# A change to a kernel

A Trainium2 kernel in raw Bass. Each change is traced through the code before it is run; then its result is given, and at the end why.

## The inputs

From the reference program:

~~~python
D_MODEL = 1024
BATCH = 1
SEQ = 256
DEPTH = 2
N_A = DEPTH // 2
N_B = DEPTH - N_A
PLE_DIM = 256
EPS = 1e-6
NEG = -1e30
BIG = 1e30
RET_HEADS = D_MODEL // 256
RET_QK_DIM = D_MODEL // RET_HEADS
RET_V_DIM = 2 * RET_QK_DIM
RET_QK_W = RET_HEADS * RET_QK_DIM
RET_V_W = RET_HEADS * RET_V_DIM
RET_CHUNK = 128
ROPE_BASE = 10000.0
NSA_DK = 128
NSA_DV = 128
NSA_W = 2 * D_MODEL
NSA_HEADS = NSA_W // NSA_DV
NSA_GROUPS = 4
NSA_HPG = NSA_HEADS // NSA_GROUPS
NSA_KV_W = NSA_GROUPS * NSA_DK
CMP_LEN = 32
CMP_STRIDE = 16
CMP_HIDDEN = 256
SEL_BLOCK = 64
N_SEL = 16
WIN = 512
Q_BLOCK = 128
DEPTH_2 = 1
CHUNK = 128
A_GROUPS = 8
A_GROUP_DIM = D_MODEL // A_GROUPS
A_WIDTH = A_GROUPS * A_GROUP_DIM
B_HEADS = 8
B_QK_DIM = 64
B_V_DIM = 2 * B_QK_DIM
B_QK_WIDTH = B_HEADS * 2 * B_QK_DIM
B_WIDTH = B_HEADS * B_V_DIM
ROPE_THETA = 10000.0
LN_EPS = 1e-5
RMS_EPS = 1e-5
DEEPNORM_ALPHA = (2 * DEPTH_2) ** 0.25
DEEPNORM_BETA = (8 * DEPTH_2) ** -0.25
IN_WIDTH = sum(IN_SIZES)
def setup_inputs(seed=0):
    out = dict(first_inputs(seed))
    for name, value in second_inputs(seed + 1).items():
        if name != "x":
            out[name + "_2"] = value
    return out
def setup_inputs(seed=0):
    import zlib
    import numpy as np
    out = dict(_drawn_inputs(seed))
    spreads = {}
    factors = {'ret_norm': 3.101,
     'ret_gn': 6.519,
     'kv_norm': 8.0,
     'cmp_pe_k': 8.0,
     'cmp_pe_v': 26.574,
     'nsa_norm': 8.0,
     'ple_norm': 24.772,
     'final_norm': 3.001,
     'a_ln_g_2': 8.0,
     'a_ln_b_2': 45.459,
     'a_b_s_2': 8.0,
     'b_lam_q1_2': 3.611,
     'b_lam_k1_2': 8.0,
     'b_lam_q2_2': 64.0,
     'b_lam_k2_2': 64.0,
     'b_subln_g_2': 31.88}
    for name, (base, spread) in spreads.items():
        noise = np.random.default_rng([zlib.crc32(name.encode()), seed]).standard_normal(out[name].shape)
        drawn = base * np.exp(spread * noise) if base else spread * noise
        out[name] = __import__('jax').numpy.asarray(drawn.astype(out[name].dtype))
    for name, factor in factors.items():
        out[name] = (out[name] * factor).astype(out[name].dtype)
    return out
~~~

## The kernel

This version passes the check below. Parts that the changes do not touch are left out, as marked.

~~~python
from contextlib import ExitStack
import numpy as np
import concourse.bass as bass
from concourse import mybir
F32 = mybir.dt.float32
F32R = mybir.dt.float32r
I32 = mybir.dt.int32
ALU = mybir.AluOpType
ACT = mybir.ActivationFunctionType
AX_X = mybir.AxisListType.X
P = 128
D = 1024
T = 256
MT = T // P
KD = D // P
PLE = 256
EPS = 1e-6
NEG = -1e30
RH, RQK, RV = 4, 256, 512
NH, NG, HPG, DK = 16, 4, 4, 128
NSA_W = NH * DK
CMP_LEN, CMP_STRIDE, CMP_HID = 32, 16, 256
NCMP = (T - CMP_LEN) // CMP_STRIDE + 1
# ... lines 24 to 30 left out
NSA_SCALE = float(DK) ** -0.5
BH, BQK, BV = 8, 64, 128
B_SCALE = float(BQK) ** -0.5
AG = 8
EPS2 = 1e-5
LAM_INIT = 0.2
ALPHA = float(2 ** 0.25)
RAW_SLOTS = 3
SPLIT_SLOTS = 4
# ... lines 40 to 46 stand in the diff
    part = np.arange(P)
    cols = {}
    cols["ident"] = np.eye(P, dtype=f)
    causal = np.where(part[None, :] <= part[:, None], 0.0, NEG).astype(f)
    cols["causal"] = np.concatenate([np.zeros((P, P), f), causal], axis=1)
    cols["upper"] = (part[:, None] <= part[None, :]).astype(f)
# ... lines 53 to 60 left out
    half = RQK // 2
    inv_r = (f(10000.0) ** (-np.arange(half, dtype=f) / f(half))).astype(f)
# ... lines 63 to 76 left out
COLUMNS = {"ple0": KD, "kv": KD, "nsa": KD, "ple1": KD, "fin": KD, "ret_gn": RH * RV // P,
           "sub_ln": 1, "pe_k": CMP_LEN, "pe_v": CMP_LEN, "a_bs": AG}
class Plan:
# ... lines 80 to 93 left out
    def half(self, name, i, part, rows=False):
# ... lines 95 to 155 left out
    def ahead(self, upto, most=AHEAD):
# ... lines 157 to 164 left out
FIRST_CUTS = (0, 1, 2, 4, 6, 8)
# ... lines 166 to 215 left out
def tensor_order(plan):
    r, m = plan.run, plan.misc
    def norm(n, pairs=range(4)):
# ... lines 219 to 284 left out
    for g in range(NG):
# ... lines 286 to 301 left out
        plan.half(fill[3][0], fill[3][1], 1)
# ... lines 303 to 306 left out
    plan.half("nsa_out1", 3, 0)
    norm("ple1", (0, 1))
    plan.half("nsa_out1", 3, 1)
# ... lines 310 to 346 left out
    for h in range(BH):
        m("D", h, 0)
        m("D", h, 1)
# ... lines 350 to 365 left out
    plan.half("wb1", 1, 0)
    m("mT", 0)
    m("mT", 1)
    plan.half("wb1", 1, 1)
    r("wo0", [0])
    m("mT", 2)
    m("mT", 3)
    r("wo1", [0])
    for part in range(MT):
# ... lines 375 to 381 stand in the diff
        o += [("onT", h, 0), ("onT", h, 1)]
    o += [("norm", "ple0", j) for j in range(4)] + [("p", 1)]
    o += [("rows", m, half) for m in range(MT) for half in range(2)] + [("cmp", "k"), ("norm", "nsa", 0), ("norm", "nsa", 1)]
    o += [("cmp", "v"), ("norm", "nsa", 2), ("norm", "nsa", 3)]
    for g in range(NG):
        o += [("PV", g, 0), ("PV", g, 1)]
    o += [("p", 2)]
    o += [("norm", "ple1", j) for j in range(4)]
    o += [("norm", "fin", j) for j in range(4)]
    o += [(n, j) for n in ("yaT", "obT", "mT") for j in range(4)]
# ... lines 392 to 404 stand in the diff
        return ("norm", "nsa", 2 + half)
    if name in ("kc", "vc", "ks", "vs", "kw", "vw"):
        return ("rows", 1, half)
    if name.startswith("ret_out"):
        return ("onT", i, 1)
    if name.startswith("nsa_out"):
# ... lines 411 to 415 left out
    if name.startswith("wa"):
        return ("yaT", two)
    if name.startswith("wb"):
        return ("obT", two)
    if name.startswith("wo"):
        return ("mT", two)
    return ("norm", "fin", two)
def build(nc, w, consts, ret_consts, out):
# ... lines 424 to 426 left out
    plan.slots(plan.chunk_no[("ks", 1)], plan.upto[("T", NG - 1, 1, HPG - 1)] + AHEAD)
    plan.raws()
    xt_no = xt_order()
    with ExitStack() as ctx:
# ... lines 431 to 437 left out
        xhi = {s: sb(f"xhi{s}", [P, KD, T], F32R) for s in "ABC"}
        xlo = {s: sb(f"xlo{s}", [P, KD, T], F32R) for s in "ABC"}
# ... lines 440 to 442 left out
        h = sb("h", [P, MT, D])
# ... lines 444 to 446 left out
        head = sb("head", [P, P + KD])
        cbuf = sb("cbuf", [P, sum(const_w[k] for k in CONST_ORDER + list(COLUMNS))])
        cv, at = {"ident": head[:, 0:P], "ret": head[:, P:P + KD]}, 0
        for k in CONST_ORDER + list(COLUMNS):
            cv[k] = cbuf[:, at:at + const_w[k]]
            at += const_w[k]
        ident = cv["ident"]
        gains = sb("gains", [P, 2, D])
        gain = [gains[:, i] for i in range(2)]
# ... lines 456 to 458 left out
        rstd = sb("rstd", [P, MT])
# ... lines 460 to 467 left out
        def carve(name, n, shape=None, start=None):
            a = here[0] if start is None else start
            here[0] = a + n
            assert here[0] <= ARENA, (name, here[0])
# ... lines 472 to 558 left out
        first_in = [sem(f"first_in{i}") for i in range(len(FIRST_CUTS) - 1)]
# ... lines 560 to 562 left out
        misc_full = [sem(f"misc_full{i}") for i in range(MISC)]
        operand_hi_done = sem("operand_hi_done")
        operand_ready = sem("operand_ready")
        x_in = [sem(f"x_in{i}") for i in range(MT)]
        const_in = sem("const_in")
        head_in = sem("head_in")
# ... lines 569 to 575 left out
        gain_in = [sem(f"gain_in{i}") for i in range(2)]
# ... lines 577 to 626 left out
        first_rows_out = sem("first_rows_out")
        rows_out = sem("rows_out")
        power_set = sem("power_set")
        hid_zero = sem("hid_zero")
        centred = sem("centred")
        scaled = sem("scaled")
# ... lines 633 to 646 left out
        misc_all = ctx.enter_context(nc.psum_tensor("misc", [P, MISC, HALF], F32))
        mps = [misc_all[:, i] for i in range(MISC)]
        shift = plan.misc_no[("S", 0, 0, 0)] % 2
        def bank(*name):
            return mps[(plan.misc_no[name] - shift) % MISC]
        def two_banks(*name):
            i = (plan.misc_no[name] - shift) % MISC
            assert i % 2 == 0
            return misc_all[:, i:i + 2]
        def misc_wait(eng, *name):
            i = plan.misc_no[name]
            eng.wait_ge(misc_full[i % MISC], i // MISC + 1)
# ... lines 659 to 669 left out
        freed, roots_done = {}, {}
        def signal(semaphore):
            count = [0]
            def on(ins):
                count[0] += 1
                ins.then_inc(semaphore, 1)
                return semaphore, count[0]
            return on
        NORMS = ["ret", "ple0", "kv", "ple1", "fin"]
        ones = gains[:, 0, 0:P]
        def scores_of(hd, mp, qt):
            at_ = mp * P if qt == 0 else 2 * P + mp * T
            return pd[hd % 2][:, at_:at_ + (qt + 1) * P]
        block = ctx.enter_context(nc.Block())
        broadcast = {"fin": (w["final_norm"].unsqueeze(0), 0), "a_g": (w["a_ln_g_2"], 1), "a_b": (w["a_ln_b_2"], 0),
                     "ln_g": (w["ln_g_2"], 1), "ln_b": (w["ln_b_2"], 0)}
        def raw_part(c):
            i, at, _ = plan.raw[c]
            return raw[i][:, at:at + len(plan.chunks[c][2]) * plan.chunks[c][3]]
        def raw_sem(c):
            return first_in[c] if c < len(first_in) else raw_in[plan.raw[c][0]]
        def cmp_x(half):
            return (xhi, xlo)[half]["A"][:].rearrange("p k t -> p (k t)").rearrange("p (l c) -> p l c", c=P)
        @block.sync
        def _(sp):
            for m in range(MT):
                sp.dma_start(h[:, m], w["x"][0, m * P:m * P + P]).then_inc(x_in[m], 16)
            for c, (key, src, ks, width, *_) in enumerate(plan.chunks):
                if plan.raw_before[c] is not None:
                    sp.wait_ge(lo_done, plan.raw_before[c] + 1)
                n = len(ks) * width
                sp.dma_start(raw_part(c).rearrange("p (k n) -> p k n", n=width), src).then_inc(raw_sem(c), 16)
                if c == 5:
                    sp.dma_start(rbuf[:, 0:trig_w], ret_consts[:, 0:trig_w]).then_inc(trig_in, 16)
                if c == 8:
                    sp.dma_start(rbuf[:, trig_w:], ret_consts[:, trig_w:]).then_inc(decay_in, 16)
                if c == 10:
# ... lines 707 to 716 stand in the diff
        @block.gpsimd
        def _(pool):
            pows = [0]
            def rsqrt(src, dst, n):
                pool.wait_ge(root_asked, pows[0] + 1)
                nc.gpsimd.tensor_tensor(dst, src, neg_half[:, 0:n], ALU.pow).then_inc(root_done, 1)
                pows[0] += 1
            def load_gain(n):
                src, slot = broadcast[n]
                pool.dma_start(gain[slot], src.to_broadcast([P, D])).then_inc(gain_in[slot], 16)
            def load_p(n):
                if n:
                    pool.wait_ge(operand_ready, xt_no[("p", n - 1)] + 1)
# ... lines 730 to 732 left out
            for m in range(MT):
                rsqrt(ms[:, m:m + 1], rstd[:, m:m + 1], 1)
            roots_done["ret"] = pows[0]
# ... lines 736 to 739 left out
            for m in range(MT):
                rsqrt(ms[:, m:m + 1], rstd[:, m:m + 1], 1)
            roots_done["ple0"] = pows[0]
            for m in range(MT):
                rsqrt(ms[:, m:m + 1], rstd[:, m:m + 1], 1)
# ... lines 745 to 751 left out
            for m in range(MT):
                rsqrt(ms[:, m:m + 1], rstd[:, m:m + 1], 1)
# ... lines 754 to 767 left out
            rsqrt(ms[:], rstd[:], MT)
# ... lines 769 to 774 left out
            load_gain("ln_g")
            load_gain("ln_b")
            for j in range(BH // 2):
                rsqrt(ms4, rs4, 4)
            for m in range(MT):
                rsqrt(ms[:, m:m + 1], rstd[:, m:m + 1], 1)
# ... lines 781 to 789 stand in the diff
            xts = [0]
            def split_until(n):
                while done[0] < min(n, len(plan.chunks)):
                    c = done[0]
                    key, _, ks, width, *_ = plan.chunks[c]
                    size = len(ks) * width
                    act.wait_ge(raw_sem(c), 16 * plan.raw[c][2])
                    if plan.slot_before[c] is not None:
                        act.wait_ge(chunk_used, plan.used_up[plan.slot_before[c]])
                    nc.scalar.activation(whi[plan.slot[c]][:, 0:size], raw_part(c), ACT.Copy).then_inc(hi_done, 1)
                    done[0] += 1
            def before_misc(*name, ahead=AHEAD):
                split_until(plan.ahead(plan.upto[name], ahead))
                misc_wait(act, *name)
            def before_block(name):
                split_until(plan.ahead(plan.upto[name]))
                block_wait(act, name)
            def hi_of(dst, src):
                nc.scalar.activation(dst, src, ACT.Copy).then_inc(operand_hi_done, 1)
                xts[0] += 1
            ssq_on, ssq_last = signal(squares_summed), []
            def square(m, nb, piece=None):
                if piece is not None:
                    act.wait_ge(residual_piece, piece)
                if ssq_last:
                    act.wait_ge(*ssq_last.pop())
                ssq_last.append(ssq_on(nc.scalar.activation(
                    junk[:, 0:HALF], h[:, m, nb * HALF:nb * HALF + HALF], ACT.Square, scale=float(D) ** -0.5,
                    accum_out=ssq[:, m, nb:nb + 1])))
# ... lines 819 to 832 stand in the diff
                                               ACT.Copy, scale=cv[n][:, k:k + 1])
                ins.then_inc(operand_hi_done, 1)
                xts[0] += 1
            def p_hi(n):
                act.wait_ge(p_rows_in, 16 * (n + 1))
                if n:
                    block_wait(act, f"emb{n - 1}_1")
                hi_of(phi[:], p_in[:])
            junk = arena[:, 8704:8704 + HALF]
            v_on, s_on, sg_on = signal(ret_values_hi), signal(ret_scores_hi), signal(ret_gate_ready)
            emb_on, sig_on = signal(ple_emb_ready), signal(ple_gate_ready)
            act.dma_start(head[:], w["head"]).then_inc(head_in, 16)
# ... lines 845 to 851 stand in the diff
                    square(m, nb)
                split_until(len(FIRST_CUTS) + m)
            def y_hi(hd):
                act.wait_ge(const_in, 16)
                for j in range(2):
                    misc_wait(act, "onT", hd, j)
                    for f in range(2):
                        k = 4 * hd + 2 * j + f
                        ins = nc.scalar.activation(xhi["BC"[k // KD]][:, k % KD], bank("onT", hd, j)[:, f * T:f * T + T],
                                                   ACT.Copy, scale=cv["ret_gn"][:, k:k + 1])
                    ins.then_inc(operand_hi_done, 1)
                    xts[0] += 1
            split_until(plan.ahead(plan.upto["ret_k1"]))
            act.wait_ge(root_done, roots_done["ret"])
            def s_hi_of(hd):
                act.wait_ge(ret_scores_decayed, hd + 1)
                s_on(nc.scalar.activation(s_hi, sTd[hd % 2], ACT.Copy))
            for hd in range(RH):
                before_block(f"ret_v{hd}")
                if hd:
                    misc_wait(act, "o", hd - 1, 1)
                for m in range(MT):
                    ins = nc.scalar.activation(v_hi[:, m], pair(f"ret_v{hd}")[m][:], ACT.Copy,
                                               scale=rstd[:, m:m + 1])
                v_on(ins)
                if hd:
                    split_until(plan.ahead(plan.upto[("onT", hd - 1, 1)]))
# ... lines 879 to 881 left out
                for m in range(MT):
                    ins = nc.scalar.activation(sg[hd % 2][:, m], pair(f"ret_g{hd}")[m][:], ACT.Silu,
                                               scale=rstd[:, m:m + 1])
                freed[f"ret_g{hd}"] = sg_on(ins)
            misc_wait(act, "o", RH - 1, 1)
            p_hi(0)
            split_until(plan.ahead(plan.upto[("onT", RH - 1, 1)]))
            y_hi(RH - 1)
            def emb_copy(n, i):
                if n != 1:
                    split_until(plan.ahead(plan.upto[f"emb{n}_{i}"]))
                block_wait(act, f"emb{n}_{i}")
                for m in range(MT):
                    ins = nc.scalar.activation(embs[n][:, m, i * HALF:i * HALF + HALF],
                                               pair(f"emb{n}_{i}")[m][:], ACT.Copy)
                freed[f"emb{n}_{i}"] = emb_on(ins)
            def ple_gate(n):
                act.wait_ge(root_done, roots_done[("ple0", "ple1", "fin")[n]])
                roots = (rstd, rstd, root_fin)[n]
                for i in range(2):
                    name = f"ple{n}_{i}"
                    split_until(plan.ahead(plan.upto[name], AHEAD if n else AHEAD - i))
                    for m in range(MT):
                        tile_wait(act, name, m)
                        freed[name] = sig_on(nc.scalar.activation(sig[i][:, m], pair(name)[m][:], ACT.Sigmoid,
                                                                  scale=roots[:, m:m + 1]))
# ... lines 908 to 911 left out
            split_until(plan.ahead(plan.upto[("norm", "ple0", 0)]))
            squares(0, 0)
            norm_hi("ple0", "A", (0, 1))
            split_until(plan.ahead(plan.upto["ret_out1"]))
# ... lines 916 to 918 left out
            norm_hi("ple0", "A", (2, 3))
# ... lines 920 to 929 left out
            def sparse_attention():
# ... lines 931 to 952 left out
                def cmp_hi(i):
# ... lines 954 to 956 left out
                    ins.then_inc(operand_hi_done, 1)
# ... lines 958 to 972 left out
                def rows_hi(j, g, s):
                    m, k0 = divmod(KD // 2 * j, KD)
                    misc_wait(act, "norm", "kv", j)
# ... lines 976 to 979 left out
                    ins.then_inc(operand_hi_done, 1)
# ... lines 981 to 1029 left out
                def gate(g):
                    name = f"nsa_g{g}"
                    before_block(name)
                    if g >= 2:
                        act.wait_ge(operand_ready, xt_no[("PV", g - 2, 1)] + 1)
# ... lines 1035 to 1038 left out
                def probsT(g, qt):
                    for kind in (("s0", "w0", "c"), ("s0", "s1", "w0", "w1", "c"))[qt]:
                        misc_wait(act, "PT", g, qt, kind)
# ... lines 1042 to 1078 left out
            def second_block():
# ... lines 1080 to 1095 left out
                def half(t, i):
# ... lines 1097 to 1101 left out
                for i in range(2):
                    block_to(f"ua{i}", half(ua, i), ACT.Gelu, ua_on)
# ... lines 1104 to 1106 left out
                trig_on(nc.scalar.activation(turns[3], turns[2], ACT.Sin, scale=0.5))
                split_until(plan.ahead(plan.upto["za0"]))
                act.wait_ge(residual_piece, 20)
                def gated_a(j):
                    before_misc("yaT", j)
                    hi_of(xhi["B"][:, 2 * j:2 * j + 2, :], bank("yaT", j).rearrange("p (k t) -> p k t", k=2))
                for i in range(2):
                    block_to(f"za{i}", half(za, i), ACT.Silu, zt_on)
                for j in range(4):
                    gated_a(j)
                def to_heads(which, i):
                    dst = {"qT": q2T, "kT": k2T}[which]
                    for j in range(2):
                        before_misc(which, i, j)
                        k = 4 * i + 2 * j
                        freed[(which, i, j)] = qkT_on(nc.scalar.activation(
                            dst[:, k:k + 2, :], bank(which, i, j)[:].rearrange("p (k t) -> p k t", k=2), ACT.Copy))
                for i in range(2):
                    to_heads("qT", i)
                    block_to(f"vh{i}", half(vh, i), ACT.Copy, vh_on)
# ... lines 1127 to 1130 left out
                def gate_tmp(name):
                    u = gt[0]
                    gt[0] += 1
                    split_until(plan.ahead(plan.upto[name]))
# ... lines 1135 to 1137 left out
                def exps(hd):
                    act.wait_ge(diff_scores_ready, 4 * hd + 4)
                    for mp in range(2):
                        for qt in range(2):
                            src = scores_of(hd, mp, qt)
                            j = 2 * mp + qt
                            ins = nc.scalar.activation(src, src, ACT.Exp, bias=nm[hd % 2][:, j:j + 1], scale=-1.0,
                                                       accum_out=ls[hd % 2][:, j:j + 1])
                    dx_on(ins)
                start = [i for i, st in enumerate(plan.sched) if st == ("misc", ("D", 0, 0))][0]
                for st in plan.sched[start:]:
                    if st[0] == "chunk":
                        name, last = st[1], st[4]
                        if last and name[:2] == "zb":
                            i = int(name[2])
                            block_to(name, half(sz, i), ACT.Silu, sz_on)
# ... lines 1154 to 1157 left out
                    if kind == "D" and st[1][2] == 1:
                        split_until(plan.ahead(plan.upto[st[1]]))
                        exps(j)
                    elif kind == "aT":
                        before_misc("aT", j)
                        freed[("aT", j)] = aT_on(nc.scalar.activation(aT[j % 2], bank("aT", j)[:, 0:384], ACT.Copy))
                    elif kind == "ob":
                        before_misc("ob", j)
                        ob_on(nc.scalar.activation(ob, bank("ob", j)[:], ACT.Copy))
                    elif kind == "obT":
                        before_misc("obT", j)
                        nc.scalar.activation(xhi["C"][:, 2 * j:2 * j + 2, :],
                                             bank("obT", j).rearrange("p (k t) -> p k t", k=2),
                                             ACT.Copy, scale=sub_gain).then_inc(operand_hi_done, 1)
                        xts[0] += 1
                    elif kind == "mT":
                        before_misc("mT", j)
                        hi_of(xhi["B"][:, 2 * j:2 * j + 2, :], bank("mT", j).rearrange("p (k t) -> p k t", k=2))
# ... lines 1176 to 1183 stand in the diff
            done = [0]
            xts = [0]
            n_pow = [0]
            step_on, h_on, sT_on, on_on = (signal(dve_step), signal(residual_piece), signal(ret_scores_ready),
                                                 signal(ret_rows_ready))
            xt_on, rope_on, xn_on = signal(operand_ready), signal(ret_rotated), signal(rows_normed)
            def split_until(n):
                while done[0] < min(n, len(plan.chunks)):
                    c = done[0]
                    key, _, ks, width, *_ = plan.chunks[c]
                    size = len(ks) * width
                    dve.wait_ge(hi_done, c + 1)
                    nc.vector.tensor_tensor(wlo[plan.slot[c]][:, 0:size], raw_part(c),
                                            whi[plan.slot[c]][:, 0:size].bitcast(F32),
                                            ALU.subtract).then_inc(lo_done, 1)
                    done[0] += 1
# ... lines 1200 to 1203 left out
            def before_misc(*name, ahead=AHEAD):
                split_until(plan.ahead(plan.upto[name], ahead))
                misc_wait(dve, *name)
            def before_block(name):
                split_until(plan.ahead(plan.upto[name]))
                block_wait(dve, name)
            def lo_of(name, dst, src, hi):
                assert xt_no[name] == xts[0], name
                xts[0] += 1
                dve.wait_ge(operand_hi_done, xts[0])
                ins = nc.vector.tensor_tensor(dst, src, hi.bitcast(F32), ALU.subtract)
                return xt_on(ins)
# ... lines 1216 to 1218 left out
                return root_done, n_pow[0]
            def norm_stats(n, m):
                dve.wait_ge(squares_summed, 4 * NORMS.index(n) + (3 + m if n != "ret" else 2 + 2 * m))
                return ask_pow(nc.vector.scalar_tensor_tensor(out=ms[:, m:m + 1], in0=ssq[:, m, 0:1], scalar=EPS,
                                                              in1=ssq[:, m, 1:2], op0=ALU.add, op1=ALU.add))
# ... lines 1224 to 1237 stand in the diff
                xts[0] += 1
                dve.wait_ge(operand_hi_done, xts[0])
                for k in (2 * j, 2 * j + 1):
                    ins = nc.vector.scalar_tensor_tensor(
                        out=xlo[s][:, k], in0=bank("norm", n, j)[:, (k % 2) * T:(k % 2) * T + T],
                        scalar=cv[n][:, k:k + 1], in1=xhi[s][:, k].bitcast(F32), op0=ALU.mult, op1=ALU.subtract)
                freed[("norm", n, j)] = xt_on(ins)
            def p_lo(n):
                lo_of(("p", n), plo[:], p_in[:], phi[:])
            def residual(names, n, s):
                for i, name in enumerate(names):
                    split_until(plan.ahead(plan.upto[name], AHEAD - i if n == "ple0" else AHEAD))
                    for m in range(MT):
                        tile_wait(dve, name, m)
                        piece = h[:, m, i * HALF:i * HALF + HALF]
                        freed[name] = h_on(nc.vector.tensor_tensor(piece, piece, pair(name)[m][:], ALU.add))
                    if i == 0:
                        norm_lo(n, s, (0, 1))
                for m in range(MT):
                    norm_stats(n, m)
                norm_lo(n, s, (2, 3))
            def ple_add(n, norm):
                for i in range(2):
                    split_until(plan.ahead(plan.upto[f"ple{n}_{i}"], AHEAD - i if norm == "kv" else AHEAD))
                    dve.wait_ge(ple_emb_ready, 2 * n + 2 if n < 2 else 6)
                    for m in range(MT):
# ... lines 1264 to 1266 left out
                        if norm == "kv" and i == 1 and m == 1:
                            norm_rows(norm, 0, asked)
                        piece = h[:, m, i * HALF:i * HALF + HALF]
                        if norm:
                            h_on(nc.vector.tensor_tensor(piece, piece, s, ALU.add))
                        else:
                            h_on(nc.vector.scalar_tensor_tensor(out=piece, in0=piece, scalar=ALPHA, in1=s,
                                                                op0=ALU.mult, op1=ALU.add))
# ... lines 1275 to 1281 stand in the diff
            for m in range(MT):
                ins = nc.vector.tensor_scalar(rope1[:, m * P:m * P + P], ident, rstd[:, m:m + 1], None, ALU.mult)
            signal(roots_spread)(ins)
            split_until(plan.chunk_no[("ret_k0", 1)] + 1)
            misc_wait(dve, "roots")
            dve.wait_ge(trig_in, 16)
            for k in ("cos", "sin"):
                freed[("roots",)] = link(nc.vector.tensor_tensor(rc[k], rc[k], bank("roots")[:, 0:T], ALU.mult))
            two = [P, 2, T]
            cos2, sin2 = rc["cos"].unsqueeze(1).to_broadcast(two), rc["sin"].unsqueeze(1).to_broadcast(two)
            for i in range(2):
                for which, dst in (("q", ret_qT), ("k", ret_kT)):
                    name = f"ret_{which}{i}"
                    before_block(name)
                    for j in range(2):
# ... lines 1297 to 1301 left out
                        nc.vector.tensor_tensor(dst[:, k], rope1[:, 0:T], rope2[:, T:2 * T], ALU.subtract)
                        ins = nc.vector.tensor_tensor(dst[:, k + 1], rope1[:, T:2 * T], rope2[:, 0:T], ALU.add)
                        dve.wait_ge(*rope_on(ins))
            v_on, sd_on = signal(ret_values_ready), signal(ret_scores_decayed)
            def values_lo(hd):
                before_block(f"ret_v{hd}")
                dve.wait_ge(root_done, roots_done["ret"])
                dve.wait_ge(ret_values_hi, hd + 1)
                for m in range(MT):
                    ins = nc.vector.scalar_tensor_tensor(
                        out=v_lo[:, m], in0=pair(f"ret_v{hd}")[m][:], scalar=rstd[:, m:m + 1],
                        in1=v_hi[:, m].bitcast(F32), op0=ALU.mult, op1=ALU.subtract)
                freed[f"ret_v{hd}"] = v_on(ins)
            def scores_lo(hd):
                dve.wait_ge(ret_scores_hi, hd + 1)
                sT_on(nc.vector.tensor_tensor(s_lo, sTd[hd % 2], s_hi.bitcast(F32), ALU.subtract))
            def decay(hd):
                before_misc("sT", hd)
                dve.wait_ge(decay_in, 16)
                ps = bank("sT", hd)
# ... lines 1322 to 1325 left out
            def group_norm(hd):
                for m in range(MT):
                    before_misc("o", hd, m)
                    link(nc.vector.bn_stats(stat[:, 0, m], bank("o", hd, m)[:]))
                    link(nc.vector.bn_aggr(aggr[:, m], stat[:, 0, m]))
                asked = ask_pow(nc.vector.tensor_scalar(small[:, 0:2], aggr[:, :, 1], EPS, None, ALU.add))
                dve.wait_ge(ret_gate_ready, hd + 1)
                if hd:
                    misc_wait(dve, "onT", hd - 1, 1)
                for m in range(MT):
                    freed[("o", hd, m)] = link(nc.vector.scalar_tensor_tensor(
                        out=on[:, m], in0=bank("o", hd, m)[:], scalar=aggr[:, m, 0:1], in1=sg[hd % 2][:, m],
                        op0=ALU.subtract, op1=ALU.mult))
                dve.wait_ge(*asked)
# ... lines 1340 to 1342 left out
            def gated(hd):
                for j in range(2):
                    before_misc("onT", hd, j)
                    assert xt_no["onT", hd, j] == xts[0]
                    xts[0] += 1
                    dve.wait_ge(operand_hi_done, xts[0])
                    for f in range(2):
                        k = 4 * hd + 2 * j + f
                        x = "BC"[k // KD]
                        ins = nc.vector.scalar_tensor_tensor(
                            out=xlo[x][:, k % KD], in0=bank("onT", hd, j)[:, f * T:f * T + T],
# ... lines 1354 to 1368 left out
            def sparse_attention():
                blk_on, sc_on, pr_on, yg_on = (
                    signal(blocks_ready), signal(scores_done), signal(probs_ready), signal(group_gated_ready))
                def cmp_lo(i):
# ... lines 1373 to 1375 left out
                    dve.wait_ge(operand_hi_done, xts[0])
# ... lines 1377 to 1382 left out
                def blocks(i, name):
# ... lines 1384 to 1386 left out
                    for b in range(2):
# ... lines 1388 to 1391 left out
                        add = pe_rows.unsqueeze(2).unsqueeze(3).to_broadcast([P, CMP_LEN, 2, NCMP])
# ... lines 1393 to 1395 left out
                def keys_lo(name, at_, n):
                    dve.wait_ge(keys_hi_ready, n)
                    for b in range(2):
                        src = pair(name)[b][:].rearrange("p (a t) -> p a t", a=2)
                        two = slice(2 * b, 2 * b + 2)
# ... lines 1401 to 1426 left out
                def rows_lo(j, g, s):
                    assert xt_no[("rows", *divmod(j, 2)) if g == "kv" else ("norm", g, j)] == xts[0]
                    xts[0] += 1
                    dve.wait_ge(operand_hi_done, xts[0])
                    m, k0 = divmod(KD // 2 * j, KD)
                    for k in range(k0, k0 + KD // 2):
                        to = slice(m * P, m * P + P)
# ... lines 1434 to 1439 left out
                asked = norm_stats("kv", 1)
# ... lines 1441 to 1473 left out
                def scores(g, qt, heads=range(HPG)):
                    K = T if qt else P
                    mask = cv["causal"][:, T - K:T].rearrange("p (b k) -> p b k", k=P)
                    for hd in heads:
                        if qt:
                            misc_wait(dve, "S", g, qt, hd)
                            misc_wait(dve, "T", g, qt, hd)
                            ps = two_banks("S", g, qt, hd)
                        else:
                            misc_wait(dve, "S", g, qt, hd)
                            ps = bank("S", g, qt, hd).unsqueeze(1)
                        for a in range(2):
                            j = 3 * hd + 1 + a
                            sc_on(nc.vector.tensor_tensor_reduce(
                                out=prob[qt][:, hd, a, 0:K].rearrange("p (b k) -> p b k", k=P),
                                in0=ps[:, :, a * P:a * P + P], in1=mask,
                                scale=-NSA_SCALE, scalar=3e38, op0=ALU.add, op1=ALU.min,
                                accum_out=nmax[qt][:, j:j + 1]))
                        reached = sc_on(nc.vector.tensor_tensor_reduce(
                            out=probc[qt][:, hd, 0:NCMP], in0=ps[:, 0, 2 * P:2 * P + NCMP],
                            in1=cv["cmp_mask"][:, qt * NCMP:(qt + 1) * NCMP],
                            scale=-NSA_SCALE, scalar=3e38, op0=ALU.add, op1=ALU.min,
# ... lines 1496 to 1516 left out
                def gated_g(g, qt):
                    misc_wait(dve, "PV", g, qt)
# ... lines 1519 to 1548 left out
            def second_block():
# ... lines 1550 to 1557 left out
                for m in range(MT):
                    asked = norm_stats("fin", m)
                norm_lo("fin", "A", (2, 3))
                dve.wait_ge(gain_in[0], 16)
                dve.wait_ge(*asked)
# ... lines 1563 to 1582 left out
                for nb in range(2):
                    split_until(plan.ahead(plan.upto[f"va{nb}"]))
                    dve.wait_ge(gelu_va_ready, nb + 1)
# ... lines 1586 to 1589 left out
                asked = ask_pow(nc.vector.tensor_scalar(ms[:], aggr[:, :, 1], EPS2, None, ALU.add))
                dve.wait_ge(gain_in[1], 16)
# ... lines 1592 to 1594 left out
                dve.wait_ge(*asked)
                dve.wait_ge(gain_in[0], 32)
# ... lines 1597 to 1650 left out
                def scores(hd, mp):
                    before_misc("D", hd, mp)
                    ps = bank("D", hd, mp)
                    for qt in range(2):
                        K = (qt + 1) * P
                        j = 2 * mp + qt
                        reached = d_on(nc.vector.tensor_tensor_reduce(
                            out=scores_of(hd, mp, qt), in0=ps[:, qt * P:qt * P + K], in1=cv["causal"][:, T - K:T],
                            scale=-B_SCALE, scalar=3e38, op0=ALU.add, op1=ALU.min,
# ... lines 1660 to 1679 left out
                start = [i for i, st in enumerate(plan.sched) if st == ("misc", ("D", 0, 0))][0]
                for st in plan.sched[start:]:
                    if st[0] == "chunk":
# ... lines 1683 to 1693 left out
                        elif name[:2] == "wb":
                            g = gate_ready(name)
                            cols = slice(int(name[2]) * HALF, int(name[2]) * HALF + HALF)
                            for m in range(MT):
# ... lines 1698 to 1700 left out
                                m_on(nc.vector.tensor_tensor(merged[:, m, cols], merged[:, m, cols], gb, ALU.add))
                        continue
                    kind, j = st[1][0], st[1][1]
                    if kind == "D":
# ... lines 1705 to 1707 left out
                    elif kind == "ob":
                        split_until(plan.ahead(plan.upto[st[1]]))
                        dve.wait_ge(ob_copied, j + 1)
                        ps = bank("ob", j)
                        link(nc.vector.tensor_tensor(ps[:], ps[:], ob, ALU.mult))
                        freed[("ob", j)] = link(nc.vector.tensor_reduce(
                            ms4, ps[:].rearrange("p (a v) -> p a v", a=4), AX_X, ALU.add))
                        dve.wait_ge(*ask_pow(nc.vector.tensor_scalar(ms4, ms4, 1.0 / BV, EPS2, ALU.mult, ALU.add)))
# ... lines 1716 to 1723 left out
                    elif kind == "obT":
                        before_misc("obT", j)
                        two = slice(2 * j, 2 * j + 2)
                        assert xt_no["obT", j] == xts[0]
                        xts[0] += 1
                        dve.wait_ge(operand_hi_done, xts[0])
                        freed[("obT", j)] = xt_on(nc.vector.scalar_tensor_tensor(
                            out=xlo["C"][:, two, :], in0=bank("obT", j).rearrange("p (k t) -> p k t", k=2),
                            scalar=sub_gain, in1=xhi["C"][:, two, :].bitcast(F32), op0=ALU.mult, op1=ALU.subtract))
                    elif kind == "mT":
                        before_misc("mT", j)
                        freed[("mT", j)] = lo_of(("mT", j), xlo["B"][:, 2 * j:2 * j + 2, :],
                                                 bank("mT", j).rearrange("p (k t) -> p k t", k=2),
                                                 xhi["B"][:, 2 * j:2 * j + 2, :])
                def scaled_rows(m, b):
                    piece = h[:, m, b * HALF:b * HALF + HALF]
                    out_on(nc.vector.scalar_tensor_tensor(
                        out=piece, in0=piece, scalar=rstd[:, m:m + 1], in1=gain[0][:, b * HALF:b * HALF + HALF],
                        op0=ALU.mult, op1=ALU.add))
                split_until(len(plan.chunks))
                for m in range(MT):
                    for nb in range(2):
                        name = f"wo{nb}"
                        tile_wait(dve, name, m)
# ... lines 1748 to 1764 stand in the diff
        @block.tensor
        def _(pe):
            def operand(blk, k, m0, m1):
                s = blk["xt"]
                if s == "P":
                    return phi[:, k, m0:m1], plo[:, k, m0:m1]
                if len(s) == 2:
                    s, k = s[k // KD], k % KD
                return xhi[s][:, k, m0:m1], xlo[s][:, k, m0:m1]
            def chunk(name, i, first, last, part=None, rows=False):
                blk = plan.blocks[name]
                key, _, ks, width, off, cols, _ = blk["chunks"][i]
# ... lines 1777 to 1781 left out
                n = len(ks) * width
# ... lines 1783 to 1786 left out
                if blk["orient"] == "nat" and (last or rows):
                    for m in range(MT):
# ... lines 1789 to 1791 left out
                        if rows:
                            pe.wait_ge(operand_ready, xt_no["rows", m, i] + 1)
                            first = i == 0
                        for j, k in enumerate(ks):
                            if m == 0 and not rows:
                                pe.wait_ge(operand_ready, xt_no[xt_needed(name, i, j)] + 1)
# ... lines 1798 to 1800 left out
                            ins = nc.tensor.matmul(o, xl, hi[:, j, off:off + cols], start=False, stop=last and j == len(ks) - 1)
# ... lines 1802 to 1805 left out
                for j, k in enumerate(ks):
                    if part is not None and j // 2 != part:
                        continue
                    if xt_needed(name, i, j) != needed:
                        needed = xt_needed(name, i, j)
                        pe.wait_ge(operand_ready, xt_no[needed] + 1)
                    start, stop = first and j == 0, last and j == len(ks) - 1
# ... lines 1813 to 1841 left out
            def transposes(dst, srcs):
                for i, (s, n) in enumerate(srcs):
                    ins = nc.tensor.transpose(dst[:, i * P:i * P + P], s, ident)
                return ins
            def misc(name):
                kind = name[0]
                ps = bank(*name)
                i = plan.misc_no[name]
                if i >= MISC:
                    pe.wait_ge(*freed[misc_names[i - MISC]])
                if kind == "norm":
# ... lines 1853 to 1863 stand in the diff
                                    if m and k % 2:
                                        ins.then_inc(misc_full[k // 2], 1)
                        return
                    else:
                        if name[1] == "kv":
                            m, k0 = divmod(KD // 2 * j, KD)
                            pe.wait_ge(rows_normed, m + 1)
                            parts = [(xn_kv[:, m, k * P:k * P + P], P) for k in range(k0, k0 + KD // 2)]
                        else:
                            pe.wait_ge(residual_piece, 4 * (NORMS.index(name[1]) - 1) + MT * (1 + j // 2))
                            parts = [(h[:, m, k * P:k * P + P], P) for k in (2 * j, 2 * j + 1) for m in range(MT)]
# ... lines 1875 to 1886 left out
                elif kind == "o":
# ... lines 1888 to 1890 left out
                    for a in range(m + 1):
                        at_ = (m + a) * P
                        sh, sl = s_hi[:, at_:at_ + P], s_lo[:, at_:at_ + P]
# ... lines 1894 to 1901 left out
                elif kind == "hidT":
                    pe.wait_ge(hidden_copied, name[1] + 1)
                    for k in range(2):
                        ins = nc.tensor.matmul(ps[:, k * HIDW:(k + 1) * HIDW], hid[0:CMP_ROWS, k * P:k * P + P],
                                               cv["cmp_sum"][0:CMP_ROWS], start=True, stop=True)
                elif kind == "bgT":
                    pe.wait_ge(branch_gates_ready, 1)
                    for m in range(MT):
                        ins = nc.tensor.transpose(ps[:, m * 3 * NH:(m + 1) * 3 * NH], hid[0:3 * NH, m * P:m * P + P],
                                                  ident[0:3 * NH, 0:3 * NH])
# ... lines 1912 to 1964 left out
                elif kind == "sa":
# ... lines 1966 to 1968 left out
                    for gg in range(2):
                        g = 2 * j + gg
                        for n in range(MT):
                            at_ = (gg * MT + n) * P
# ... lines 1973 to 1984 left out
                elif kind in ("qT", "kT"):
                    half, j = name[1:]
                    which = int(kind == "kT")
                    pe.wait_ge(rotated_ready, 4 * half + 2 * which + 2)
# ... lines 1989 to 2017 left out
                ins.then_inc(misc_full[i % MISC], 1)
# ... lines 2019 to 2068 left out
~~~

## The check

Each version is built for the chip and then run in the instruction-level simulator with its race detector on. The run must end, and the outputs must be finite and agree with the reference within bounds. A version can fail by a data race, a semaphore race, a deadlock, NaN or inf, wrong values, a read of memory that it has not written, or a refusal by the build. The simulator fills memory that was never written with NaN and refuses most reads of bytes that still belong to an earlier tile.

## Change 1, to the kernel above

~~~diff
--- before.py
+++ after.py
@@ -40,7 +40,7 @@
 AHEAD = 3
 CH = 2048
 MISC = 4
-WARM = (4, 3)
+WARM = (4, 1)
 HALF = 512
 def shape_constants():
     f = np.float32
@@ -375,7 +375,7 @@
         plan.half("wo0", 1, part)
         plan.half("wo1", 1, part)
 def xt_order():
-    o = [("norm", "ret", j) for j in range(4)]
+    o = [("norm", "ret", k) for k in range(KD)]
     for h in range(RH):
         if h == RH - 1:
             o += [("p", 0)]
@@ -392,13 +392,13 @@
     return {n: i for i, n in enumerate(o)}
 def xt_needed(name, i, j):
     if name == "ret_q0":
-        return ("norm", "ret", (FIRST_CUTS[i] + j) // 2)
+        return ("norm", "ret", FIRST_CUTS[i] + j)
     half = min(i, 1)
     two = 2 * half + j // 2
     pairs = {"ret_q": "ret", "ret_k": "ret", "ret_v": "ret", "ret_g": "ret", "ple0_": "ple0", "ple1_": "ple1"}
     for k, n in pairs.items():
         if name.startswith(k):
-            return ("norm", n, two)
+            return ("norm", n, 2 * two + 1 if n == "ret" else two)
     if name == "nsa_b":
         return ("norm", "nsa", 2 + j // 4)
     if name.startswith("nsa_q") or name.startswith("nsa_g"):
@@ -707,10 +707,7 @@
                     sp.dma_start(cbuf[:], consts).then_inc(const_in, 16)
             for i in range(2 * MT):
                 m, half = divmod(i, 2)
-                if i == 1:
-                    sp.wait_ge(first_rows_out, 1)
-                else:
-                    sp.wait_ge(rows_out, 1 + i // 2 + i // 3)
+                sp.wait_ge((first_rows_out, rows_out)[m], half + 1)
                 sp.dma_start(out[0, m * P:m * P + P, half * HALF:half * HALF + HALF],
                              h[:, m, half * HALF:half * HALF + HALF]).then_inc(stored, 16)
             sp.wait_ge(stored, 16 * 2 * MT)
@@ -781,9 +778,11 @@
                 if m == 0:
                     roots_done["out"] = pows[0]
                     pool.wait_ge(gain_in[0], 48)
-                    pool.wait_ge(scaled, 1)
-                    piece = h[:, 0, HALF:D]
-                    nc.gpsimd.tensor_tensor(piece, piece, gain[0][:, HALF:D], ALU.add).then_inc(first_rows_out, 1)
+                    for b in range(2):
+                        pool.wait_ge(scaled, b + 1)
+                        piece = h[:, 0, b * HALF:b * HALF + HALF]
+                        nc.gpsimd.tensor_tensor(piece, piece, gain[0][:, b * HALF:b * HALF + HALF], ALU.add)\
+                            .then_inc(first_rows_out, 1)
         @block.scalar
         def _(act):
             done = [0]
@@ -819,14 +818,18 @@
             def squares(first, nb):
                 for m in range(MT):
                     square(m, nb, first + nb * MT + m + 1)
+            def first_norm_hi():
+                for k in range(KD):
+                    misc_wait(act, "norm", "ret", k // 2)
+                    hi_scaled = nc.scalar.activation(xhi["A"][:, k], bank("norm", "ret", k // 2)[:, (k % 2) * T:(k % 2) * T + T],
+                                                     ACT.Copy, scale=cv["ret"][:, k:k + 1])
+                    hi_scaled.then_inc(operand_hi_done, 1)
+                    xts[0] += 1
+                    split_until(sum(cut <= k for cut in FIRST_CUTS))
             def norm_hi(n, s, pairs=range(4)):
-                if n == "ret":
-                    split_until(1)
                 for j in pairs:
-                    before_misc("norm", n, j, ahead=0 if n == "ret" else 1 + j // 2)
+                    before_misc("norm", n, j, ahead=1 + j // 2)
                     norm_hi_pair(n, s, j)
-                    if n == "ret":
-                        split_until(j + 2)
             def norm_hi_pair(n, s, j):
                 for k in (2 * j, 2 * j + 1):
                     ins = nc.scalar.activation(xhi[s][:, k], bank("norm", n, j)[:, (k % 2) * T:(k % 2) * T + T],
@@ -845,7 +848,7 @@
             act.wait_ge(warm_set, 1)
             nc.scalar.activation(ssq[:, 0, 0:1], gains[:, 0, 0:1], ACT.Copy)
             act.wait_ge(head_in, 16)
-            norm_hi("ret", "A")
+            first_norm_hi()
             for m in range(MT):
                 act.wait_ge(x_in[m], 16)
                 for nb in range(2):
@@ -1176,8 +1179,9 @@
                 split_until(len(plan.chunks))
                 act.wait_ge(centred, 1)
                 act.wait_ge(root_done, roots_done["out"])
-                piece = h[:, 0, HALF:D]
-                nc.scalar.activation(piece, piece, ACT.Copy, scale=rstd[:, 0:1]).then_inc(scaled, 1)
+                for b in range(2):
+                    piece = h[:, 0, b * HALF:b * HALF + HALF]
+                    nc.scalar.activation(piece, piece, ACT.Copy, scale=rstd[:, 0:1]).then_inc(scaled, 1)
             second_block()
         @block.vector
         def _(dve):
@@ -1224,14 +1228,19 @@
             def norm_rows(n, m, asked):
                 dve.wait_ge(*asked)
                 xn_on(nc.vector.tensor_scalar(xn_kv[:, m], h[:, m], rstd[:, m:m + 1], None, ALU.mult))
+            def first_norm_lo():
+                for k in range(KD):
+                    assert xt_no["norm", "ret", k] == xts[0]
+                    xts[0] += 1
+                    dve.wait_ge(operand_hi_done, xts[0])
+                    freed[("norm", "ret", k // 2)] = xt_on(nc.vector.scalar_tensor_tensor(
+                        out=xlo["A"][:, k], in0=bank("norm", "ret", k // 2)[:, (k % 2) * T:(k % 2) * T + T],
+                        scalar=cv["ret"][:, k:k + 1], in1=xhi["A"][:, k].bitcast(F32), op0=ALU.mult, op1=ALU.subtract))
+                    split_until(sum(cut <= k for cut in FIRST_CUTS))
             def norm_lo(n, s, pairs=range(4)):
-                if n == "ret":
-                    split_until(1)
                 for j in pairs:
-                    before_misc("norm", n, j, ahead=0 if n == "ret" else AHEAD if (n, j) == ("ple0", 0) else 1 + j // 2)
+                    before_misc("norm", n, j, ahead=AHEAD if (n, j) == ("ple0", 0) else 1 + j // 2)
                     norm_lo_pair(n, s, j)
-                    if n == "ret":
-                        split_until(j + 2)
             def norm_lo_pair(n, s, j):
                 name = ("norm", n, j)
                 assert xt_no[name] == xts[0], name
@@ -1275,7 +1284,7 @@
                         if norm == "kv" and i == 1 and m == 0:
                             asked = norm_stats(norm, 0)
             nc.vector.memset(gains[:, 0, 0:T], 1.0).then_inc(warm_set, 1)
-            norm_lo("ret", "A")
+            first_norm_lo()
             norm_stats("ret", 0)
             asked = norm_stats("ret", 1)
             dve.wait_ge(*asked)
@@ -1748,17 +1757,14 @@
                         piece = h[:, m, nb * HALF:nb * HALF + HALF]
                         freed[name] = link(nc.vector.tensor_tensor(piece, piece, pair(name)[m][:], ALU.add))
                         link(nc.vector.bn_stats(stat[:, nb, m], piece))
-                        if m and nb == 0:
-                            dve.wait_ge(*asked)
-                            dve.wait_ge(gain_in[0], 48)
-                            scaled_rows(0, 0)
                     link(nc.vector.bn_aggr(aggr[:, m], stat[:, :, m, :]))
                     asked = ask_pow(nc.vector.tensor_scalar(ms[:, m:m + 1], aggr[:, m, 1:2], EPS2, None, ALU.add))
                     dve.wait_ge(gain_in[1], 32)
                     centred_on(nc.vector.scalar_tensor_tensor(out=h[:, m], in0=h[:, m], scalar=aggr[:, m, 0:1],
                                                               in1=gain[1], op0=ALU.subtract, op1=ALU.mult))
-                    dve.wait_ge(centred, m + 1)
+                dve.wait_ge(centred, MT)
                 dve.wait_ge(*asked)
+                dve.wait_ge(gain_in[0], 48)
                 for b in range(2):
                     scaled_rows(1, b)
             second_block()
@@ -1853,11 +1859,10 @@
                     j = name[2]
                     if name[1] == "ret":
                         if j == 0:
-                            for m in range(MT):
+                            pe.wait_ge(head_in, 16)
+                            for m, ks in ((0, range(0, 5)), (1, range(0, 2)), (0, range(5, KD)), (1, range(2, KD))):
                                 pe.wait_ge(x_in[m], 16)
-                                if m == 0:
-                                    pe.wait_ge(head_in, 16)
-                                for k in range(KD):
+                                for k in ks:
                                     to = bank("norm", "ret", k // 2)
                                     at_ = (k % 2) * T + m * P
                                     ins = nc.tensor.transpose(to[:, at_:at_ + P], h[:, m, k * P:k * P + P], ident)
~~~

### Trace

1. Hunks in order.
- `WARM` goes from (4, 3) to (4, 1). It is used only in lines left out.
- `xt_order` replaces four ("norm","ret",j) entries with eight, one per k. `xt_needed` returns k for ret_q0 and `2 * two + 1` for the other ret blocks.
- SP output waits become `(first_rows_out, rows_out)[m]` at `half + 1`.
- Pool adds gain[0] to both halves of h[:,0], with two increments of `first_rows_out`.
- ScalarE gets `first_norm_hi`: one `operand_hi_done` per k, PSUM bank k//2. `norm_hi` loses its ret cases and the call changes.
- The ScalarE tail scales both halves of h[:,0], with two `scaled` increments.
- VectorE gets `first_norm_lo`: one `operand_ready` per k, bank k//2. `norm_lo` loses its ret cases.
- The VectorE tail drops `scaled_rows(0, 0)`, moves the gain wait, and waits for `centred` once at MT.
- TensorE transposes run as m0 k0-4, m1 k0-1, m0 k5-7, m1 k2-7.

2. WARM. Does one fewer warm-up count touch data? The users are not printed, so nothing is concluded from it.

3. Operand numbering. ret_q0 has cuts (0,1,2,4,6,8). Chunk 0 gives k=0, chunk 1 gives k=1, chunk 2 with j=1 gives 2+1=3, and chunk 4 with j=1 gives 7. For the other ret blocks `two` runs 0 to 3, so the needed entry is 1, 3, 5 or 7, the later k of each pair. PE waits `xt_no[...] + 1`, that is 2, 4, 6 or 8. `first_norm_lo` asserts `xt_no["norm", "ret", k] == xts[0]`, and both engines advance eight times. Later names shift by four on both sides, because every printed wait goes through `xt_no` or `xts[0]`. The numbering holds.

4. Transposes. Could a bank be announced before it is full? The increment is under `if m and k % 2`. Bank 0 gets m0 k0,k1 in the first group and m1 k0,k1 in the second, so misc_full[0] becomes 1 at m1 k1. Bank 1 has m0 k2,k3 from group one and is announced at m1 k3. Bank 2 has m0 k4 in group one, k5 in group three, and m1 k4,k5 last. Bank 3 ends at m1 k7. `pe.wait_ge(head_in, 16)` precedes all groups and x_in[m] precedes each. After misc_full[0] PE writes only banks 2, 3 and 1, and each of those is read only after its own increment, so PE never meets a reader in one bank here.

5. Weight splits. `sum(cut <= k for cut in FIRST_CUTS)` gives 1,2,3,3,4,4,5,5 for k = 0..7. Does a cycle form over the four split slots? At k=6 ScalarE splits chunk 4; if its slot belonged to chunk 0 it waits on `chunk_used`. PE's chunk 0 needs operand_ready 1 and the lo split of chunk 0, both of which come from k=0 work on ScalarE and VectorE. Chunk 4 therefore waits only on earlier work. Both engines leave the loop at five chunks, as the old `split_until(j + 2)` with j=3 did. No cycle appears.

6. The handoff between ScalarE and VectorE in one bank. The old pair loop ran both k of a bank and only then incremented: the other printed hi routines show it too, as in `y_hi`, where `ins.then_inc(operand_hi_done, 1)` stands after the inner f loop. The new one has `hi_scaled.then_inc(operand_hi_done, 1)` inside the k loop.
 First trip: ScalarE reads bank 0 columns 0:256 for k=0 and sets operand_hi_done to 1. VectorE waits for 1 and reads `bank("norm", "ret", 0)[:, 0:256]`. Meanwhile ScalarE copies chunk 0 and reads bank 0 columns 256:512 for k=1.
 Is there anything that holds ScalarE's k=1 until VectorE's k=0 is done? ScalarE waits on misc_full[0] (already 1) and, in `split_until(1)`, on raw_sem(0) and perhaps a slot. None is raised by VectorE's k=0 read.
 Middle trip, k=2 and 3: ScalarE reads bank 1 columns 0:256, increments to 3, splits chunk 2, and reads columns 256:512. VectorE on 3 reads columns 0:256 of bank 1. Again no wait runs from VectorE back to ScalarE.
 Last trip, k=6 and 7: bank 3, operand_hi_done 7. ScalarE's chunk 4 split lies between and may wait on chunk_used, but that concerns an earlier chunk, which needs operand 0 rather than operand 6. VectorE's k=6 read stays unordered with ScalarE's k=7 read.

7. Do those reads count? The bytes are disjoint and both are reads, so no value is overwritten between them. However, the Trainium skill's PSUM page says that ScalarE and VectorE touching one bank in one 32-partition quadrant at the same time raise a collision, with read against read and disjoint columns included, and that colliding readers get wrong data. All 128 partitions are used by both, so every quadrant is shared. The guard it asks for is by bank and quadrant, and the change removes it. The finding is an unordered access pair by two engines on banks 0 to 3. Whether the detector treats a read pair as a conflict is not printed.

8. Freed banks. `freed[("norm", "ret", k // 2)]` is overwritten by the odd k, so its count covers both VectorE reads, and ScalarE's reads precede these through operand_hi_done. Reuse by PE is ordered.

9. Operands and constants. `cv["ret"]` is in `head`; ScalarE waits `head_in` before `first_norm_hi`, and VectorE inherits that through operand_hi_done. Engine and memory are legal for all the operands of shape [128, 256]. xhi["A"][:, k] is written by ScalarE before the VectorE read of the same k.

10. Tail, row block 0. VectorE writes h[:,0] and sets centred 1. ScalarE waits `centred` 1 and the out root, scales halves 0 and 1, and sets `scaled` 1 and 2. Pool waits 1 then 2, adds gain[0] after gain_in[0] 48, and sets first_rows_out 1 and 2. SP's i=0 and i=1 wait for exactly those. Pool's m=1 power comes later, and nothing ScalarE needs for `scaled` 2 depends on it. No cycle.

11. Tail, row block 1. `rows_out` is now raised twice, by scaled_rows(1,0) and (1,1), and SP's i=2 and 3 wait for 1 and 2. The removed wait inside the loop ordered h[:,0] before its own in-place scaling on VectorE, which has moved to ScalarE. `dve.wait_ge(centred, MT)` covers h[:,1]; `asked` holds the m=1 root; gain_in[0] 48 still precedes the read of gain[0]. The two `centred` increments come from one strict FIFO queue with m=0 first, so ScalarE's wait for 1 is met by the right one.

12. Weighing. Numbering, splits, transposes and tail hold. The only fault found is step 6: per-k increments let VectorE read a PSUM bank while ScalarE reads its other half, met at the start on bank 0. It alters no value in a model that ignores bank timing, so a pass remains quite possible. The forecast is a PSUM bank conflict reported as a race, with moderate confidence.

Verdict before the run: it fails with a data race (chance of passing: 46 in 100).

### Result

The version failed with a data race.

~~~text
PsumBankConflict: PSUM bank conflict (core 0): DVE READ(misc) and the earlier Activation READ(misc) both use PSUM bank 4, partitions 0-31, and nothing orders them: the earlier instruction is Activation instruction #5 and engine DVE is only synchronized with Activation instructions through #3.
Prior Instruction I-440 : ACT Activation wait:S[misc_full0]>=1 out=[dt.float32r@xhiA_set+256:[[2048, 128], [1, 256]]] in=[dt.float32@misc_set+256:[[2048, 128], [1, 256]], 0, dt.float32@head_set+129:[[136, 128], [1, 1]], 0] func=ActivationFunctionType.Copy  update:S[operand_hi_done]++1
Current Instruction I-1569 : DVE TensorScalarPtr wait:S[operand_hi_done]>=1 out=[dt.float32r@xloA_set:[[2048, 128], [1, 256]]] in=[dt.float32@misc_set:[[2048, 128], [1, 256]], dt.float32@head_set+128:[[136, 128], [1, 1]], dt.float32@xhiA_set:[[2048, 128], [1, 256]]] op0=AluOpType.mult reverse0=False op1=AluOpType.subtract reverse1=False apply_transpose=False is_tensor_scalar_addr=False is_scalar_tensor_tensor=True is_tensor_tensor_scan=False negate_second_output=False  update:S[operand_ready]++1
~~~

## Trying a fix

Step 6 found this: I-440 is ScalarE's k=1 read at `misc_set+256`, I-1569 is VectorE's k=0 read, released by `operand_hi_done` >= 1. The repair makes VectorE wait for both ScalarE reads of a bank, while both engines keep one increment per k.

~~~diff
--- before.py
+++ after.py
@@ -1233,5 +1233,5 @@
                     assert xt_no["norm", "ret", k] == xts[0]
                     xts[0] += 1
-                    dve.wait_ge(operand_hi_done, xts[0])
+                    dve.wait_ge(operand_hi_done, 2 * (k // 2) + 2)
                     freed[("norm", "ret", k // 2)] = xt_on(nc.vector.scalar_tensor_tensor(
                         out=xlo["A"][:, k], in0=bank("norm", "ret", k // 2)[:, (k % 2) * T:(k % 2) * T + T],
~~~

VectorE now waits for 2, 2, 4, 4, 6, 6, 8, 8, so ScalarE's odd read precedes both VectorE reads of each bank. ScalarE splits chunk 4 before count 8, but that needs at most chunk 0's use and low parts of chunks 0 to 3, produced after VectorE's k=0 to 4. No cycle shows. The looser tail waits and the unprinted `WARM` users remain the main risk of a fault that this one hid. Chance of passing: 85 in 100.

The patched version passed the check.

The new wait orders the reported pair in bank 0 and the like pairs in the other three banks, and the run reports no conflict. The patched version was not run on a chip. The patch cures the fault and gives up part of the per-k handoff: VectorE's even k now waits for ScalarE's odd k. Holding ScalarE's odd read on `operand_ready` would be another place for the order; it was not tried. "At most chunk 0's use" was a guess at the left-out slot plan.

## Why change 1 failed

The deciding rule stands on the Trainium skill's PSUM page: two engines must not touch one bank and quadrant at once, read against read included, disjoint columns too. Before the change, `norm_hi_pair` raised its count after both reads of a pair, and ScalarE then moved to another bank. The page measures wrong data and an error on overlap, so a run on a chip could return wrong values. Whether these reads overlap in time on a chip, with a weight copy between ScalarE's two reads, was not measured.

The trace in hindsight. The forecast was right. Steps 6 and 7 decided it and hold. Step 2 is false: "one fewer warm-up count" should be two, since the second entry of `WARM` falls from 3 to 1. The result settles step 7's doubt whether the detector counts a read pair: it does. The message names only the k=0 and k=1 pair; step 6's later pairs in the other banks were not reported. No second fault showed: the patched version passed with the numbering and tail of steps 3, 10 and 11 unchanged.

To carry over. When a change signals a consumer per half of a PSUM bank instead of per bank, check whether the producer's next access, read or write, stays in that bank and in a 32-partition quadrant that the consumer on another engine uses, with nothing to order the two: even two unordered reads of disjoint columns conflict there.
